# A change to a kernel

A Trainium2 kernel in Tile for eight cores. Each change is traced through the code before it is run; then its result is given, and at the end why.

## The inputs

From the reference program:

~~~python
D_MODEL = 2048
BATCH = 1
SEQ = 256
DEPTH = 1
HEAD_DIM = 128
A_Q_HEADS = 8
A_KV_HEADS = 2
A_WINDOW = 128
A_BLOCK = 128
B_HEADS = 8
GRID_W = 64
B_WIN_R = 8
B_WIN_C = 16
B_QBLK_R = 8
B_QBLK_C = 16
D_FF = 5632
MACARON_W = 0.5
RMS_EPS = 1e-6
NEG_INF = -1e30
A_Q_W = A_Q_HEADS * HEAD_DIM
A_KV_W = A_KV_HEADS * HEAD_DIM
B_W = B_HEADS * HEAD_DIM
IN_PROJ_W = A_Q_W + 2 * A_KV_W + 3 * B_W + 2 * D_MODEL
kernel_name = "hybrid_window_gqa_natten2d_macaron"
_drawn_inputs = setup_float32
def setup_float32(seed: int = 0) -> dict:
    key = jax.random.key(0)
    ks = jax.random.split(key, 20)
    f32 = jnp.float32
    def w(k, shape, fan_in):
        return jax.random.normal(k, shape, f32) * (fan_in ** -0.5)
    def gain(k):
        return 1.0 + 0.05 * jax.random.normal(k, (DEPTH, D_MODEL), f32)
    return {
        "x": jax.random.normal(ks[0], (BATCH, SEQ, D_MODEL), f32),
        "ffn1_pre_g": gain(ks[1]),
        "ffn1_w_in": w(ks[2], (DEPTH, D_MODEL, 2 * D_FF), D_MODEL),
        "ffn1_w_out": w(ks[3], (DEPTH, D_FF, D_MODEL), D_FF),
        "ffn1_post_g": gain(ks[4]),
        "mix_pre_g": gain(ks[5]),
        "w_in": w(ks[6], (DEPTH, D_MODEL, IN_PROJ_W), D_MODEL),
        "b_gate": 0.01 * jax.random.normal(ks[7], (DEPTH, 2 * D_MODEL), f32),
        "sink_a": jax.random.normal(ks[8], (DEPTH, A_Q_HEADS), f32),
        "rpb_b": 0.02 * jax.random.normal(ks[9], (DEPTH, B_HEADS, 2 * B_WIN_R - 1, 2 * B_WIN_C - 1), f32),
        "w_up_a": w(ks[10], (DEPTH, A_Q_W, D_MODEL), A_Q_W),
        "w_up_b": w(ks[11], (DEPTH, B_W, D_MODEL), B_W),
        "w_out": w(ks[12], (DEPTH, D_MODEL, D_MODEL), D_MODEL),
        "mix_post_g": gain(ks[13]),
        "ffn2_pre_g": gain(ks[14]),
        "ffn2_w_in": w(ks[15], (DEPTH, D_MODEL, 2 * D_FF), D_MODEL),
        "ffn2_w_out": w(ks[16], (DEPTH, D_FF, D_MODEL), D_FF),
        "ffn2_post_g": gain(ks[17]),
    }
def setup_float32(seed=0):
    import zlib
    import numpy as np
    out = dict(_drawn_inputs(seed))
    spreads = {}
    factors = {'b_gate': 8.0, 'rpb_b': 6.602, 'ffn2_post_g': 3.582}
    for name, (base, spread) in spreads.items():
        noise = np.random.default_rng([zlib.crc32(name.encode()), seed]).standard_normal(out[name].shape)
        drawn = base * np.exp(spread * noise) if base else spread * noise
        out[name] = __import__('jax').numpy.asarray(drawn.astype(out[name].dtype))
    for name, factor in factors.items():
        out[name] = (out[name] * factor).astype(out[name].dtype)
    return out
def setup_inputs():
    return {k: jnp.asarray(v).astype(jnp.bfloat16) for k, v in setup_float32(0).items()}
~~~

## The kernel

This version passes the check below. Parts that the changes do not touch are left out, as marked.

~~~python
import numpy as np
import ml_dtypes
import concourse.bass as bass
from concourse import mybir
BF = mybir.dt.bfloat16
F32 = mybir.dt.float32
ACT = mybir.ActivationFunctionType
ALU = mybir.AluOpType
AX = mybir.AxisListType
NCORE = 8
D = 2048
KC = 16
FSH = 704
EPS = 1e-6
NEG = -1e30
SCALE = 128 ** -0.5
SYNC = mybir.DependencyInfo(mybir.DependencyClass.Sync, mybir.DependencyReason.DATA)
def input_shard_spec():
# ... lines 19 to 25 stand in the diff
    }
def _tables():
    p = np.arange(128)
    ident = np.eye(128, dtype=np.float32)
    anti = ident[::-1].copy()
    sel = (p[:, None] % 16 == np.arange(16)[None, :]).astype(np.float32)
    ones = np.full((128, 128), 1.0 / D, np.float32)
    const = np.concatenate([ident, anti, sel, ones], axis=1)
    q = np.arange(256)
    qc = q % 64
    cs = np.clip(qc - 8, 0, 48)
    valid = (qc[None, :] >= cs[:, None]) & (qc[None, :] < cs[:, None] + 16)
# ... lines 38 to 41 left out
    per = []
    for c in range(8):
        tabs = []
        for s in range(2):
            if c < 4:
                h = 2 * c + s
                tabs.append(rev(np.where(d <= 128, -(2.0 ** -(h + 1)) * d, NEG)))
            else:
                tabs.append(rev(mb))
# ... lines 51 to 56 left out
        per.append(np.concatenate([tab, oh, fl], axis=1))
    per = np.concatenate(per, axis=0)
    return const.astype(ml_dtypes.bfloat16), per.astype(ml_dtypes.bfloat16)
def kernel(tc, ins, outs):
    with tc.sbuf_pool(name="wp", bufs=1) as wp, tc.sbuf_pool(name="ap", bufs=1) as ap, \
            tc.psum_pool(name="ps", bufs=8) as pp:
        with tc.manual_schedule():
            _body(tc, ins, outs, wp, ap, pp)
def _body(tc, ins, outs, wp, ap, pp):
# ... lines 66 to 69 left out
    per_d = nc.inline_tensor(per_np, name="core_tab")
    rpb_pad = nc.dram_tensor("rpb_pad", [14, 128], BF)
    mm = nc.tensor.matmul
    V, S = nc.vector, nc.scalar
    def bank(dt=F32):
        return pp.tile([128, 512 if dt == F32 else 1024], dt, name="bank", tag="bank")
    def st(shape, dt, name, tag=None):
        return ap.tile(shape, dt, name=name, tag=tag or name)
    pid = nc.sync.partition_id()
    xs = []
    for j in range(2):
        xt = st([128, 2, 1024], BF, f"x{j}")
        xs += [xt[:, :, 0:512], xt[:, :, 512:1024]]
    rs_recv = [st([128, 4, 512], BF, f"rs{h}") for h in range(2)]
    u2t = [st([128, 8, KC, 16], BF, f"u2_{h}") for h in range(2)]
    r2b = [st([128, 8, 16], F32, f"r2b_{h}") for h in range(2)]
    r3b = [st([128, 8, 16], F32, f"r3b_{h}") for h in range(2)]
# ... lines 87 to 94 stand in the diff
        def xfer(out_ap, in_ap, **kw):
            s = next(sem_iter)
            inc = cc.remote_dma_broadcast_einops(out_ap, in_ap, remote_sem=s, **kw)
            cc.wait_inc(s, inc, acquire=[out_ap])
        wlog = []
        def wdma(out_, in_, depth=4, after=None):
            d = nc.sync.dma_start(out=out_, in_=in_)
            if len(wlog) >= depth:
                tc.add_manual_dep(d.ins, wlog[-depth].ins.name, SYNC, reason="depth")
            if after is not None:
                tc.add_manual_dep(d.ins, after.ins.name, SYNC, reason="after")
            wlog.append(d)
        x = ins["x"][0].rearrange("(t p) d -> p t d", p=128)
        def win_loader(w):
            v = ins[w][0].rearrange("(c p) (two f) -> p c two f", p=128, two=2)
            tiles = []
            def load(c, **kw):
                t = wp.tile([128, 2 * FSH], BF, name=f"win{c}", tag=f"win{c}")
# ... lines 113 to 156 stand in the diff
        g0 = st([16, 128], BF, "g0")
# ... lines 158 to 164 stand in the diff
        wtile = st([128, 512], BF, "wtile", "P0")
        V.memset(wtile[:], 0.0)
        onesf = st([128, 128], F32, "onesf")
        V.memset(onesf[:], 1.0)
        dum = st([128, 1], F32, "dum")
        V.memset(dum[:], 1.0)
        def table(func):
            S.activation(dum[:], dum[:], func)
        table(ACT.Sqrt)
        gpid = nc.gpsimd.partition_id()
        gn = st([128, 128], BF, "gn")
        V.memset(gn[:], 0.0)
        for i, g in enumerate(["ffn1_post_g", "mix_pre_g", "mix_post_g", "ffn2_pre_g", "ffn2_post_g"]):
            nc.gpsimd.dma_start(out=gn[i * 16:(i + 1) * 16, :], in_=ins[g][0, :].rearrange("(c p) -> c p", p=128))
        bg = ins["b_gate"][0, :].rearrange("(a f) -> a f", a=2)
        for a in range(2):
# ... lines 181 to 186 stand in the diff
        V.memset(pad[:], 0.0)
        for s in range(2):
            nc.gpsimd.dma_start(out=pad[7 * s:7 * s + 7, 48:79],
                                in_=ins["rpb_b"][0, bass.ds(g4 * 2 + s, 1), 4:11, :].rearrange("a r c -> (a r) c"))
        nc.gpsimd.dma_start(out=rpb_pad[:, :], in_=pad[:])
        biasb = st([128, 2, 2, 256], BF, "biasb")
        for s in range(2):
            for T in range(2):
                for a in range(2):
                    src = bass.AP(rpb_pad, (7 * s + 2 - 2 * T + a) * 128, [[1, 64], [128, 4], [1, 64]])
                    nc.gpsimd.dma_start(out=biasb[a * 64:(a + 1) * 64, s, T, :].rearrange("p (r k) -> p r k", r=4), in_=src)
        wb = bank()
        for i in range(9):
            mm(wb[:], lhsT=wtile[:, 0:128], rhs=wtile[:], start=True, stop=True)
        gps0 = bank(BF)
        nc.tensor.transpose(gps0[:, 0:16], g0[:], ident[0:16, 0:16])
        gt0 = st([128, 16], F32, "gt0")
        V.tensor_copy(gt0[:], gps0[:, 0:16])
        u1t = [st([128, 8, 256], BF, f"u1_{i}", f"part{i}") for i in range(2)]
        u1 = [u1t[c // 8][:, c % 8, :] for c in range(KC)]
        def xpose(j):
            tp = bank(BF)
            for k in range(4):
                for t in range(2):
                    nc.tensor.transpose(tp[:, k * 256 + t * 128: k * 256 + (t + 1) * 128],
                                        xs[j][:, t, k * 128:(k + 1) * 128], ident)
            for k in range(4):
                c = j * 4 + k
                src = tp[:, k * 256:(k + 1) * 256]
                if k % 2 == 0:
                    V.tensor_scalar(u1[c], src, gt0[:, c:c + 1], None, ALU.mult)
                else:
                    S.activation(u1[c], src, ACT.Copy, scale=gt0[:, c:c + 1])
        prs = [bank() for _ in range(5)]
        def in1(c, i):
            for a in range(2):
# ... lines 223 to 233 stand in the diff
        nc.tensor.transpose(gps[:, 0:128], gn[:], ident)
        gt = st([128, 84], F32, "gt")
        V.tensor_copy(gt[:], gps[:, 0:84])
        def gain(i):
            return gt[:, i * 16:(i + 1) * 16]
        def ex(g):
            return g.unsqueeze(2).to_broadcast([128, 16, 16])
        gh = st([128, 3, 16], F32, "gh")
        gg = st([128, 2, 16], F32, "gg")
        for i, (post, wgt) in enumerate([(0, 0.5), (2, 1.0), (4, 0.5)]):
            V.tensor_scalar(gh[:, i, :], gain(post), wgt, None, ALU.mult)
        for i, pre in enumerate([1, 3]):
            V.tensor_tensor(gg[:, i, :], gh[:, i, :], gain(pre), ALU.mult)
# ... lines 247 to 253 stand in the diff
        ss = st([128, 2], F32, "ss")
        V.tensor_reduce(ss[:], ssq[:], AX.X, ALU.add)
        rt0 = st([128, 2], F32, "rt0")
        S.activation(rt0[:], ss[:], ACT.Sqrt, bias=epst[:], scale=1.0 / D)
        table(ACT.Silu)
        r0 = st([128, 2], F32, "r0")
        V.reciprocal(r0[:], rt0[:])
        dg = st([128, 2, 128], F32, "dg")
        for t in range(2):
            V.tensor_scalar(dg[:, t, :], ident, r0[:, t:t + 1], None, ALU.mult)
        fl = st([128, 4], F32, "fl")
        V.tensor_copy(fl[:], per[:, 1040:1044])
        V.scalar_tensor_tensor(biasb[:].rearrange("p s t k -> p (s t k)"), biasb[:].rearrange("p s t k -> p (s t k)"),
# ... lines 267 to 299 stand in the diff
            for c in range(KC):
                o = t * 256 + c * 16
# ... lines 302 to 321 stand in the diff
            else:
# ... lines 323 to 328 stand in the diff
            for c in range(KC):
                mm(b[:, c * 16:(c + 1) * 16], lhsT=rv[:, c // 4, (c % 4) * 128:(c % 4 + 1) * 128], rhs=sel, start=True, stop=True)
            F3 = b[:, 0:256].rearrange("p (c t) -> p c t", c=16)
            sq = st([128, 256], BF, "sq", f"sq{half}")
# ... lines 333 to 342 stand in the diff
                for c in range(KC):
                    mm(s[:, 0:16], lhsT=onesd, rhs=sqt[:, c * 16:(c + 1) * 16], start=(c == 0), stop=(c == KC - 1))
                rt = st([128, 16], F32, "rt", f"rt{nm}{half}")
                S.activation(rt[:], s[:, 0:16], ACT.Sqrt, bias=epst[:])
                r = st([128, 16], F32, "r", f"r{nm}{half}")
                V.reciprocal(r[:], rt[:])
# ... lines 349 to 360 stand in the diff
            marks["us", half, stage] = V.tensor_tensor(us[:], fg[:], xg[half][:], ALU.add)
            xfer(ud[half], us[:], repeat="R p c t -> S p R c t")
            V.tensor_tensor(fh[:], F3, ex(gh[:, stage, :]), ALU.mult)
            V.tensor_tensor(fh[:], fh[:], rb, ALU.mult)
# ... lines 365 to 376 stand in the diff
            except StopIteration:
                pass
        def run(fs):
            for f in fs:
# ... lines 381 to 402 stand in the diff
        q = st([128, 2, 256], BF, "q")
        k = st([128, 2, 256], BF, "k")
# ... lines 405 to 440 stand in the diff
            for s in range(2):
                nc.tensor.transpose(b[:, s * 128:(s + 1) * 128], vT[:, s, :], ident)
            S.activation(v[:, half, :, :].rearrange("p a b -> p (a b)"), b[:, 0:256], ACT.Copy)
        tg = st([128, 2, 2, 256], BF, "tg", "tt")
        th = st([128, 2, 2, 256], F32, "th", "x0")
        gb_ = {}
        def gates(half, a, m):
            if m == 0:
                gb_[half, a] = bank()
            b = gb_[half, a]
            for c in range(KC):
                mm(b[:, m * 128:(m + 1) * 128], lhsT=wg[:, a, c, m * 128:(m + 1) * 128], rhs=u2[half][:, :, c, :],
                   start=(c == 0), stop=(c == KC - 1))
# ... lines 454 to 526 stand in the diff
            b = bank()
# ... lines 528 to 536 stand in the diff
        def mix_out(half):
            part = st([128, 4, 512], BF, "part", f"part{half}")
            for j in range(4):
                b = bank()
                for kt in range(2):
# ... lines 542 to 631 stand in the diff
~~~

## The check

Each version is built for the chip and then run in the instruction-level simulator with its race detector on. The run must end, and the outputs must be finite and agree with the reference within bounds. A version can fail by a data race, a semaphore race, a deadlock, NaN or inf, wrong values, a read of memory that it has not written, or a refusal by the build. The simulator fills memory that was never written with NaN and refuses most reads of bytes that still belong to an earlier tile. Tile gives a tile its slot at its first write; tiles of one tag take their slots in the order in which the code first writes them, while other ready work may be reordered; a deadlock over slots is found when the kernel is built.

## Change 1, to the kernel above

~~~diff
--- before.py
+++ after.py
@@ -19,7 +19,7 @@
     c8 = ("core_a", "core_b", "hbm")
     return {
         "ffn1_w_out": (None, c8, None),
-        "ffn2_w_out": (None, c8, None),
+        "ffn2_w_out": (None, None, c8),
         "w_out": (None, c8, None),
         "w_up_a": (None, None, c8),
         "w_up_b": (None, None, c8),
@@ -87,8 +87,12 @@
     att = [st([128, 8, 256], BF, f"att{i}") for i in range(2)]
     u3 = [a[:].rearrange("p r (c t) -> p r c t", c=KC) for a in att]
     u2 = [u[:] for u in u2t]
-    fins = [u[:].rearrange("p a b c -> p (a b c)") for u in u2t]
-    shared = [t[:] for t in (*rs_recv, *u2t, *r2b, *r3b, *att)]
+    fins = [u[:].rearrange("p r c t -> p r (c t)") for u in u2t]
+    hnat = [r[:].rearrange("p a b -> p (a b)") for r in rs_recv]
+    sqr = [st([128, 8, 2], F32, f"sqr{h}") for h in range(2)]
+    wqkv = wp.tile([128, 3, KC, 256], BF, name="wqkv")
+    hall = wqkv[:].rearrange("p a c f -> p (a c f)").rearrange("p (h r k t) -> p h r k t", h=2, r=8, k=6)
+    shared = [t[:] for t in (*rs_recv, *u2t, *r2b, *r3b, *att, *sqr, wqkv)]
     coll = tc.collective(replica_groups=[list(range(NCORE))], shared_outs=shared, sems=60)
     with coll as cc:
         sem_iter = iter(cc.sems)
@@ -113,44 +117,40 @@
                 tiles.append(t)
                 wdma(t[:].rearrange("p (a f) -> p a f", a=2), v[:, c, :, bass.ds(pid * FSH, FSH)], **kw)
             return tiles, load
-        def load_wo(w, **kw):
-            w = ins[w]
-            t5 = wp.tile([128, D], BF, name="wo5", tag="wo5")
-            wdma(t5[64:128, :], w[0, 0:64, :], **kw)
-            tiles = []
-            for j in range(4):
-                t = wp.tile([128, 5, 512], BF, name=f"wo{j}", tag=f"wo{j}")
-                wdma(t[:], w[0, 64:704, j * 512:(j + 1) * 512].rearrange("(k p) f -> p k f", p=128), **kw)
-                tiles.append(t)
-            return tiles, t5
+        wo5 = wp.tile([128, D], BF, name="wo5")
+        nc.gpsimd.memset(wo5[0:64, :], 0.0)
+        wo = [wp.tile([128, 5, 512], BF, name=f"wo{j}") for j in range(4)]
         w1, load1 = win_loader("ffn1_w_in")
+        for j, cs in enumerate([(0, 1), (2, 3, 4), (5, 6, 7), range(8, KC)]):
+            wdma(xs[j], x[:, :, j * 512:(j + 1) * 512])
+            for c in cs:
+                load1(c)
+        w1_last = wlog[-1]
+        w = ins["ffn1_w_out"]
+        wdma(wo5[64:128, :], w[0, 0:64, :])
         for j in range(4):
-            wdma(xs[j], x[:, :, j * 512:(j + 1) * 512])
-            load1(j)
-        for c in range(4, KC):
-            load1(c)
-        wo1 = load_wo("ffn1_w_out")
+            wdma(wo[j][:], w[0, 64:704, j * 512:(j + 1) * 512].rearrange("(k p) f -> p k f", p=128))
         wm = ins["w_in"][0].rearrange("(c p) f -> p c f", p=128)
         b4 = pid // 4
         rel = b4 * (pid % 4)
-        wqkv = wp.tile([128, 3, KC, 256], BF, name="wqkv")
         for i, off in enumerate([pid * 256 + b4 * 512, b4 * 1536 + rel * 256 + 1024, b4 * 2304 + rel * 256 + 1280]):
-            for hh in range(2):
-                wdma(wqkv[:, i, hh * 8:(hh + 1) * 8, :], wm[:, hh * 8:(hh + 1) * 8, bass.ds(off, 256)], depth=3)
+            for hh in range(4):
+                wdma(wqkv[:, i, hh * 4:(hh + 1) * 4, :], wm[:, hh * 4:(hh + 1) * 4, bass.ds(off, 256)])
         wg = wp.tile([128, 2, KC, 256], BF, name="wg")
         wup = wp.tile([128, 2, 8, 256], BF, name="wup")
         wout = wp.tile([128, 2, D], BF, name="wout")
         def load_gates(after):
             for i, off in enumerate([4608, 6656]):
-                for hh in range(2):
-                    wdma(wg[:, i, hh * 8:(hh + 1) * 8, :], wm[:, hh * 8:(hh + 1) * 8, bass.ds(pid * 256 + off, 256)], depth=3, after=after)
+                for hh in range(4):
+                    wdma(wg[:, i, hh * 4:(hh + 1) * 4, :], wm[:, hh * 4:(hh + 1) * 4, bass.ds(pid * 256 + off, 256)], after=after)
         def load_up():
             for i, n in enumerate(["w_up_a", "w_up_b"]):
-                wdma(wup[:, i, :, :], ins[n][0].rearrange("(h p) f -> p h f", p=128), depth=3)
+                for hh in range(2):
+                    wdma(wup[:, i, hh * 4:(hh + 1) * 4, :], ins[n][0].rearrange("(h p) f -> p h f", p=128)[:, hh * 4:(hh + 1) * 4, :])
             for i in range(2):
-                wdma(wout[:, i, :], ins["w_out"][0, i * 128:(i + 1) * 128, :], depth=3)
+                for hh in range(2):
+                    wdma(wout[:, i, hh * 1024:(hh + 1) * 1024], ins["w_out"][0, i * 128:(i + 1) * 128, hh * 1024:(hh + 1) * 1024])
         w2, load2 = win_loader("ffn2_w_in")
-        spid = S.partition_id()
         cst = st([128, 400], BF, "cst")
         S.dma_start(out=cst[:, 0:128], in_=const_d[:, 0:128])
         ident, anti, sel, onesd = cst[:, 0:128], cst[:, 128:256], cst[:, 256:272], cst[:, 272:400]
@@ -158,7 +158,6 @@
         S.dma_start(out=g0[:], in_=ins["ffn1_pre_g"][0, :].rearrange("(c p) -> c p", p=128))
         S.dma_start(out=cst[:, 128:400], in_=const_d[:, 128:400])
         per = st([128, 1044], BF, "per")
-        S.dma_start(out=per[:], in_=per_d[bass.ds(spid * 128, 128), :])
         tab, onehot = per[:, 0:1024], per[:, 1024:1040]
         epst = st([128, 1], F32, "epst")
         V.memset(epst[:], EPS)
@@ -181,6 +180,10 @@
             nc.gpsimd.dma_start(out=gn[80 + 2 * a:82 + 2 * a, :],
                                 in_=bg[a, bass.ds(gpid * 256, 256)].rearrange("(c p) -> c p", p=128))
         g4 = gpid % 4
+        d = nc.gpsimd.dma_start(out=per[:], in_=per_d[bass.ds(gpid * 128, 128), :])
+        tc.add_manual_dep(d.ins, w1_last.ins.name, SYNC, reason="later")
+        gp = st([128, 256], BF, "gp")
+        nc.gpsimd.dma_start(out=gp[:], in_=ins["ffn2_post_g"][0, bass.ds(gpid * 256, 256)].partition_broadcast(128))
         sink0 = st([128, 2], BF, "sink0")
         nc.gpsimd.dma_start(out=sink0[:], in_=ins["sink_a"][0, bass.ds(g4 * 2, 2)].partition_broadcast(128))
         pad = st([14, 128], BF, "pad")
@@ -223,11 +226,11 @@
                 o = i * 128 if a == 0 else 768 + i * 128
                 mm(prs[i][:, a * 256:(a + 1) * 256], lhsT=w1[c][:, o:o + 128], rhs=u1[c],
                    start=(c == 0 and a == 0), stop=(c == KC - 1), skip_group_check=True)
-        K1 = 10
+        K1 = 13
         xpose(0)
         for c in range(K1):
-            if c in (0, 2, 5):
-                xpose({0: 1, 2: 2, 5: 3}[c])
+            if c in (1, 4, 7):
+                xpose({1: 1, 4: 2, 7: 3}[c])
             for i in range(5):
                 in1(c, i)
         gps = bank(BF)
@@ -247,7 +250,7 @@
         hb = st([128, 4], F32, "hb")
         V.tensor_scalar(hb[:], gt[:, 80:84], 0.5, None, ALU.mult)
         ssq = st([128, 2, 4], F32, "ssq")
-        junk = st([128, 512], BF, "junk")
+        junk = st([128, 512], BF, "junk", "P1")
         for t in range(2):
             for j in range(4):
                 S.activation(junk[:], xs[j][:, t, :], ACT.Square, accum_out=ssq[:, t, j:j + 1])
@@ -267,33 +270,34 @@
                                fl[:, 0:1], tab, ALU.mult, ALU.add)
         sink = st([128, 2], F32, "sink")
         V.tensor_scalar(sink[:], sink0[:], fl[:, 1:2], fl[:, 2:3], ALU.mult, ALU.add)
-        mx = bank()
-        for c in range(KC):
-            mm(mx[:, 0:256], lhsT=w1[c][:, 640:768], rhs=u1[c], start=(c == 0), stop=(c == KC - 1))
         rps = bank()
         mm(rps[:, 0:256], lhsT=onesf[:], rhs=dg[:].rearrange("p a b -> p (a b)"), start=True, stop=True)
         r0b = st([128, 256], F32, "r0b")
         V.tensor_copy(r0b[:], rps[:, 0:256])
         t1 = st([128, 11, 256], BF, "t1", "tt")
         s1 = st([128, 6, 256], BF, "s1", "ss_")
-        h1 = st([128, 6, 256], BF, "h1", "hh")
-        V.tensor_tensor(t1[:, 0, :], mx[:, 0:256], r0b[:], ALU.mult)
-        S.activation(s1[64:128, 5, :], t1[0:64, 0, :], ACT.Silu)
+        hh = st([128, 6, 256], BF, "hh")
+        V.memset(hh[0:64, 0, :], 0.0)
         def glu1(i):
             V.tensor_tensor(t1[:, 1 + 2 * i:3 + 2 * i, :], prs[i][:].rearrange("p (a n) -> p a n", a=2),
                             r0b[:].unsqueeze(1).to_broadcast([128, 2, 256]), ALU.mult)
             S.activation(s1[64:128, i, :], t1[0:64, 1 + 2 * i, :], ACT.Silu)
             S.activation(s1[0:64, i + 1, :], t1[64:128, 1 + 2 * i, :], ACT.Silu)
-            if i == 0:
-                V.tensor_tensor(h1[64:128, 0, :], s1[64:128, 0, :], t1[64:128, 0, :], ALU.mult)
-            else:
-                V.tensor_tensor(h1[:, i, :], s1[:, i, :], t1[:, 2 * i, :], ALU.mult)
+            if i > 0:
+                V.tensor_tensor(hh[:, i, :], s1[:, i, :], t1[:, 2 * i, :], ALU.mult)
             if i == 4:
-                V.tensor_tensor(h1[:, 5, :], s1[:, 5, :], t1[:, 10, :], ALU.mult)
+                V.tensor_tensor(hh[:, 5, :], s1[:, 5, :], t1[:, 10, :], ALU.mult)
         for i in range(5):
             for c in range(K1, KC):
                 in1(c, i)
             glu1(i)
+            if i == 0:
+                mx = bank()
+                for c in range(KC):
+                    mm(mx[:, 0:256], lhsT=w1[c][:, 640:768], rhs=u1[c], start=(c == 0), stop=(c == KC - 1))
+                V.tensor_tensor(t1[:, 0, :], mx[:, 0:256], r0b[:], ALU.mult)
+                S.activation(s1[64:128, 5, :], t1[0:64, 0, :], ACT.Silu)
+                V.tensor_tensor(hh[64:128, 0, :], s1[64:128, 0, :], t1[64:128, 0, :], ALU.mult)
         table(ACT.Sqrt)
         xo = bank()
         for t in range(2):
@@ -302,20 +306,18 @@
                 mm(xo[:, o:o + 16], lhsT=xs[c // 4][:, t, (c % 4) * 128:(c % 4 + 1) * 128], rhs=onehot, start=True, stop=True)
         resid = [st([128, KC, 16], F32, f"resid{t}") for t in range(2)]
         xg = [st([128, KC, 16], F32, f"xg{t}") for t in range(2)]
-        def own_x():
-            for t in range(2):
-                V.tensor_copy(resid[t][:].rearrange("p c t -> p (c t)"), xo[:, t * 256:(t + 1) * 256])
-                V.tensor_tensor(xg[t][:], resid[t][:], ex(gain(1)), ALU.mult)
-        def out_mms(h, wo, half, j):
+        for t in range(2):
+            V.tensor_copy(resid[t][:].rearrange("p c t -> p (c t)"), xo[:, t * 256:(t + 1) * 256])
+            V.tensor_tensor(xg[t][:], resid[t][:], ex(gain(1)), ALU.mult)
+        def out_mms(half, j):
             b = bank()
             sl = slice(half * 128, (half + 1) * 128)
-            tiles, t5 = wo
-            fs = [lambda: mm(b[:], lhsT=h[64:128, 0, sl], rhs=t5[64:128, j * 512:(j + 1) * 512], start=True, stop=False)]
-            for k in range(5):
-                fs.append(lambda k=k: mm(b[:], lhsT=h[:, k + 1, sl], rhs=tiles[j][:, k, :], start=False, stop=(k == 4)))
-            return b, fs
+            def f(k):
+                w = wo5[:, j * 512:(j + 1) * 512] if k == 0 else wo[j][:, k - 1, :]
+                return lambda: mm(b[:], lhsT=hh[:, k, sl], rhs=w, start=(k == 0), stop=(k == 5))
+            return b, [f(k) for k in range(6)]
         def evac_send(b, part, half, j, scale=None):
-            if j % 2 == 0:
+            if j % 2 == 1:
                 S.activation(part[:, j, :], b[:], ACT.Copy, **({} if scale is None else {"scale": scale}))
             elif scale is None:
                 V.tensor_copy(part[:, j, :], b[:])
@@ -323,6 +325,7 @@
                 V.tensor_scalar(part[:, j, :], b[:], scale, None, ALU.mult)
             xfer(rs_recv[half][:, j, :], part[:, j, :], rearrange="R (S p) f -> S (R p) f")
         marks = {}
+        hbf = st([128, KC, 2, 16], BF, "hbf")
         def rs_norm(half, stage, nxt):
             rv = rs_recv[half]
             b = bank()
@@ -333,10 +336,7 @@
             S.activation(sq[:], b[:, 0:256], ACT.Square)
             fh = st([128, 16, 16], F32, "fh", f"fh{half}")
             fg = st([128, 16, 16], F32, "fg", f"fg{half}")
-            if nxt is not None:
-                V.tensor_tensor(fg[:], F3, ex(gg[:, stage, :]), ALU.mult)
-            else:
-                V.tensor_tensor(fh[:], F3, ex(gh[:, stage, :]), ALU.mult)
+            V.tensor_tensor(fg[:], F3, ex(gg[:, stage, :]), ALU.mult)
             yield
             def stat(sqt, nm):
                 s = bank()
@@ -349,12 +349,6 @@
                 return r
             r1 = stat(sq, "a")
             rb = r1[:].unsqueeze(1).to_broadcast([128, 16, 16])
-            if nxt is None:
-                V.tensor_tensor(fh[:], fh[:], rb, ALU.mult)
-                y = st([128, 16, 16], BF, "y", f"us{half}")
-                V.tensor_tensor(y[:], fh[:], resid[half][:], ALU.add)
-                marks["y", half] = y
-                return
             ud, rd, nextpre = nxt
             V.tensor_tensor(fg[:], fg[:], rb, ALU.mult)
             us = st([128, 16, 16], BF, "us", f"us{half}")
@@ -365,12 +359,14 @@
             h = resid[half]
             V.tensor_tensor(h[:], fh[:], h[:], ALU.add)
             sq2 = st([128, 256], BF, "sq2", f"sq{half}")
+            yield
             S.activation(sq2[:], h[:].rearrange("p c t -> p (c t)"), ACT.Square)
-            yield
             r2 = stat(sq2, "b")
             xfer(rd[half][:], r2[:], repeat="R p t -> S p R t")
             if nextpre is not None:
                 V.tensor_tensor(xg[half][:], h[:], ex(gain(nextpre)), ALU.mult)
+            else:
+                V.tensor_copy(hbf[:, :, half, :], h[:])
         def step(g):
             try:
                 next(g)
@@ -381,22 +377,22 @@
                 f()
         parts = [st([128, 4, 512], BF, "part", f"part{h}") for h in range(2)]
         for j in range(4):
-            b, fs = out_mms(h1, wo1, 0, j)
+            b, fs = out_mms(0, j)
             run(fs)
             evac_send(b, parts[0], 0, j)
-        own_x()
         nA = rs_norm(0, 0, (u2, r2b, 3))
         nB = rs_norm(1, 0, (u2, r2b, 3))
         for j in range(4):
-            b, fs = out_mms(h1, wo1, 1, j)
+            b, fs = out_mms(1, j)
             run(fs[0:2])
             if j == 1:
                 step(nA)
             run(fs[2:6])
+            if j == 1:
+                step(nA)
             evac_send(b, parts[1], 1, j)
-            if j == 1 or j == 2:
+            if j == 2:
                 step(nA)
-        load_gates(marks["us", 0, 0])
         vpid = V.partition_id()
         sel1 = (vpid + 6) // 8
         sels = [sel1 * (1 - vpid // 4), sel1]
@@ -405,36 +401,25 @@
         v = st([128, 2, 2, 128], BF, "v")
         def proj(half, i, s, b, o):
             for c in range(KC):
-                mm(b[:, o:o + 128], lhsT=wqkv[:, i, c, s * 128:(s + 1) * 128], rhs=u2[half][:, :, c, :],
+                marks["proj"] = mm(b[:, o:o + 128], lhsT=wqkv[:, i, c, s * 128:(s + 1) * 128], rhs=u2[half][:, :, c, :],
                    start=(c == 0), stop=(c == KC - 1))
-        def qkv(half, n):
+        def rfl(r, half):
+            return r[half][:].rearrange("p r t -> p (r t)")
+        rq = [st([128, 128], F32, f"rq{half}", f"osb{half}") for half in range(2)]
+        def q_evac(half, b):
             sl = slice(half * 128, (half + 1) * 128)
-            b = bank()
-            proj(half, 0, 0, b, 0)
-            proj(half, 0, 1, b, 128)
-            if n:
-                step(n)
-            proj(half, 1, 0, b, 256)
-            if n:
-                step(n)
-            proj(half, 1, 1, b, 384)
-            rflat = r2b[half][:].rearrange("p r t -> p (r t)")
-            rq = st([128, 128], F32, "rq", f"rq{half}")
-            V.tensor_scalar(rq[:], rflat, SCALE, None, ALU.mult)
+            V.tensor_scalar(rq[half][:], rfl(r2b, half), SCALE, None, ALU.mult)
             V.tensor_tensor(q[:, :, sl], b[:, 0:256].rearrange("p (a n) -> p a n", a=2),
-                            rq[:].unsqueeze(1).to_broadcast([128, 2, 128]), ALU.mult)
-            for s in range(2):
-                V.tensor_tensor(k[:, s, sl], b[:, 256:512].rearrange("p (a n) -> p a n", a=2)[:, bass.ds(sels[s], 1), :],
-                                rflat.unsqueeze(1), ALU.mult)
-            b = bank()
-            proj(half, 2, 0, b, 0)
-            proj(half, 2, 1, b, 128)
-            if n:
-                step(n)
+                            rq[half][:].unsqueeze(1).to_broadcast([128, 2, 128]), ALU.mult)
+        def kv_evac(half, b):
+            sl = slice(half * 128, (half + 1) * 128)
             vT = st([128, 2, 128], BF, "vT", f"vT{half}")
-            for s in range(2):
-                V.tensor_tensor(vT[:, s:s + 1, :], b[:, 0:256].rearrange("p (a n) -> p a n", a=2)[:, bass.ds(sels[s], 1), :],
-                                rflat.unsqueeze(1), ALU.mult)
+            rf = rfl(r2b, half).unsqueeze(1)
+            for s in range(2):
+                V.tensor_tensor(k[:, s, sl], b[:, 0:256].rearrange("p (a n) -> p a n", a=2)[:, bass.ds(sels[s], 1), :], rf, ALU.mult)
+            for s in range(2):
+                V.tensor_tensor(vT[:, s:s + 1, :], b[:, 256:512].rearrange("p (a n) -> p a n", a=2)[:, bass.ds(sels[s], 1), :],
+                                rf, ALU.mult)
             return vT
         def vtrans(half, vT):
             b = bank(BF)
@@ -454,73 +439,53 @@
             if m == 1:
                 sl = slice(half * 128, (half + 1) * 128)
                 V.tensor_tensor(tg[:, a, :, sl], b[:, 0:256].rearrange("p (m n) -> p m n", m=2),
-                                r2b[half][:].rearrange("p r t -> p (r t)").unsqueeze(1).to_broadcast([128, 2, 128]), ALU.mult)
-        def gate_tanh(a):
-            for m in range(2):
-                S.activation(th[:, a, m, :], tg[:, a, m, :], ACT.Tanh, bias=hb[:, 2 * a + m:2 * a + m + 1], scale=0.5)
-        vTA = qkv(0, nB)
-        table(ACT.Exp)
-        load_up()
-        for c in range(6):
-            load2(c, depth=3)
-        vtrans(0, vTA)
-        vTB = qkv(1, None)
-        gates(0, 0, 0)
-        def scores(s):
+                                rfl(r2b, half).unsqueeze(1).to_broadcast([128, 2, 128]), ALU.mult)
+        def gate_tanh(half):
+            sl = slice(half * 128, (half + 1) * 128)
+            for a in range(2):
+                for m in range(2):
+                    S.activation(th[:, a, m, sl], tg[:, a, m, sl], ACT.Tanh, bias=hb[:, 2 * a + m:2 * a + m + 1], scale=0.5)
+        nsink = st([128, 2], F32, "nsink")
+        V.tensor_scalar(nsink[:], sink[:], -1.0, None, ALU.mult)
+        def scores(T):
             b = bank()
-            for T in range(2):
-                o = b[:, T * 256:(T + 1) * 256]
+            for s in range(2):
+                o = b[:, s * 256:(s + 1) * 256]
                 mm(o, lhsT=anti, rhs=biasb[:, s, T, :], start=True, stop=False)
                 mm(o, lhsT=q[:, s, T * 128:(T + 1) * 128], rhs=k[:, s, :], start=False, stop=True)
-            nm = st([128, 2], F32, f"nm{s}")
-            V.tensor_reduce(nm[:], b[:].rearrange("p (t k) -> p t k", t=2), AX.X, ALU.max)
-            V.tensor_scalar(nm[:], nm[:], sink[:, s:s + 1], -1.0, ALU.max, ALU.mult)
-            P = st([128, 2, 256], BF, f"P{s}")
-            den = st([128, 2], F32, f"den{s}")
-            for T in range(2):
-                S.activation(P[:, T, :], b[:, T * 256:(T + 1) * 256], ACT.Exp, bias=nm[:, T:T + 1], accum_out=den[:, T:T + 1])
-            es = st([128, 2], F32, f"es{s}")
-            S.activation(es[:], nm[:], ACT.Exp, bias=sink[:, s:s + 1])
+            mx_ = st([128, 2], F32, f"mx{T}")
+            V.tensor_reduce(mx_[:], b[:].rearrange("p (s k) -> p s k", s=2), AX.X, ALU.max)
+            nm = st([128, 2], F32, f"nm{T}")
+            V.scalar_tensor_tensor(nm[:], mx_[:], -1.0, nsink[:], ALU.mult, ALU.min)
+            P = st([128, 2, 256], BF, f"P{T}")
+            den = st([128, 2], F32, f"den{T}")
+            es = st([128, 2], F32, f"es{T}")
+            for s in range(2):
+                S.activation(P[:, s, :], b[:, s * 256:(s + 1) * 256], ACT.Exp, bias=nm[:, s:s + 1], accum_out=den[:, s:s + 1])
+            V.tensor_tensor(es[:], nm[:], sink[:], ALU.add)
+            S.activation(es[:], es[:], ACT.Exp)
             V.tensor_tensor(den[:], den[:], es[:], ALU.add)
             V.reciprocal(den[:], den[:])
-            for T in range(2):
-                V.tensor_scalar(P[:, T, :], P[:, T, :], den[:, T:T + 1], None, ALU.mult)
+            for s in range(2):
+                V.tensor_scalar(P[:, s, :], P[:, s, :], den[:, s:s + 1], None, ALU.mult)
             return P
-        def ptrans(s, P):
+        def ptrans(T, P):
             b = bank(BF)
-            for kt in range(2):
-                for T in range(2):
-                    nc.tensor.transpose(b[:, kt * 256 + T * 128: kt * 256 + (T + 1) * 128], P[:, T, kt * 128:(kt + 1) * 128], ident)
-            PT = st([128, 2, 256], BF, f"PT{s}", ["dg", "r0b"][s])
-            V.tensor_copy(PT[:].rearrange("p a b -> p (a b)"), b[:, 0:512])
+            for s in range(2):
+                for kt in range(2):
+                    nc.tensor.transpose(b[:, (2 * s + kt) * 128:(2 * s + kt + 1) * 128], P[:, s, kt * 128:(kt + 1) * 128], ident)
+            PT = st([128, 2, 2, 128], BF, f"PT{T}", ["dg", "r0b"][T])
+            V.tensor_copy(PT[:].rearrange("p a b c -> p (a b c)"), b[:, 0:512])
             return PT
-        def pv(s, PT):
+        def pv(T, PT):
             b = bank()
-            for kt in range(2):
-                mm(b[:, 0:256], lhsT=v[:, kt, s, :], rhs=PT[:, kt, :], start=(kt == 0), stop=(kt == 1))
-            osb = st([128, 256], BF, f"osb{s}")
-            marks["osb", s] = S.activation(osb[:], b[:, 0:256], ACT.Copy)
-            xfer(att[s][:], osb[:], repeat="R p n -> S p R n")
-        P0 = scores(0)
-        vtrans(1, vTB)
-        P1 = scores(1)
-        gates(0, 0, 1)
-        gates(0, 1, 0)
-        gates(0, 1, 1)
-        PT0 = ptrans(0, P0)
-        gates(1, 0, 0)
-        PT1 = ptrans(1, P1)
-        pv(0, PT0)
-        gates(1, 0, 1)
-        pv(1, PT1)
-        gate_tanh(0)
-        gates(1, 1, 0)
-        gates(1, 1, 1)
-        gate_tanh(1)
-        table(ACT.Sqrt)
-        for c in range(6, KC):
-            load2(c, depth=3, after=marks["osb", 1])
-        mT = st([128, 2, 256], BF, "mT")
+            for s in range(2):
+                for kt in range(2):
+                    mm(b[:, s * 128:(s + 1) * 128], lhsT=v[:, kt, s, :], rhs=PT[:, s, kt, :], start=(kt == 0), stop=(kt == 1))
+            osb = st([128, 256], BF, f"osb{T}")
+            marks["osb", T] = S.activation(osb[:], b[:, 0:256], ACT.Copy)
+            xfer(att[T][:], osb[:], repeat="R p n -> S p R n")
+        mT = st([128, 2, 256], BF, "mT", "ss_")
         gy = st([128, 2, 2, 256], F32, "gy", "x1")
         def up(half):
             sl = slice(half * 128, (half + 1) * 128)
@@ -528,9 +493,9 @@
             for a in range(2):
                 for m in range(2):
                     for i in range(8):
-                        s, hp = i // 4, i % 4
-                        mm(b[:, (2 * a + m) * 128:(2 * a + m + 1) * 128], lhsT=wup[:, a, 2 * hp + s, m * 128:(m + 1) * 128],
-                           rhs=att[s][:, 4 * a + hp, sl], start=(i == 0), stop=(i == 7))
+                        hp, s = i // 2, i % 2
+                        mm(b[:, (2 * a + m) * 128:(2 * a + m + 1) * 128], lhsT=wup[:, a, i, m * 128:(m + 1) * 128],
+                           rhs=att[half][:, 4 * a + hp, s * 128:(s + 1) * 128], start=(i == 0), stop=(i == 7))
                 V.scalar_tensor_tensor(gy[:, a, :, sl], th[:, a, :, sl], 1.0,
                                        b[:, a * 256:(a + 1) * 256].rearrange("p (m n) -> p m n", m=2), ALU.add, ALU.mult)
             V.tensor_tensor(mT[:, :, sl], gy[:, 0, :, sl], gy[:, 1, :, sl], ALU.add)
@@ -542,90 +507,170 @@
                     mm(b[:], lhsT=mT[:, kt, half * 128:(half + 1) * 128], rhs=wout[:, kt, j * 512:(j + 1) * 512],
                        start=(kt == 0), stop=(kt == 1))
                 evac_send(b, part, half, j, scale=0.5)
+        b = bank()
+        for s in range(2):
+            proj(0, 0, s, b, s * 128)
+            if s == 0:
+                load_gates(marks["proj"])
+        step(nB)
+        q_evac(0, b)
+        b = bank()
+        proj(0, 1, 0, b, 0)
+        step(nB)
+        proj(0, 1, 1, b, 128)
+        proj(0, 2, 0, b, 256)
+        proj(0, 2, 1, b, 384)
+        vTA = kv_evac(0, b)
+        step(nB)
+        table(ACT.Exp)
+        load_up()
+        for c in range(6):
+            load2(c, depth=3)
+        vtrans(0, vTA)
+        gates(0, 0, 0)
+        b = bank()
+        for i in range(2):
+            for s in range(2):
+                proj(1, 1 + i, s, b, (2 * i + s) * 128)
+        vTB = kv_evac(1, b)
+        b = bank()
+        proj(1, 0, 0, b, 0)
+        P0 = scores(0)
+        proj(1, 0, 1, b, 128)
+        q_evac(1, b)
+        vtrans(1, vTB)
+        gates(0, 0, 1)
+        P1 = scores(1)
+        PT0 = ptrans(0, P0)
+        gates(0, 1, 0)
+        pv(0, PT0)
+        PT1 = ptrans(1, P1)
+        gates(0, 1, 1)
+        gate_tanh(0)
+        pv(1, PT1)
+        for c in range(6, KC):
+            load2(c, depth=3)
+        gates(1, 0, 0)
         up(0)
-        up(1)
+        table(ACT.Sqrt)
         mix_out(0)
-        mix_out(1)
         nA = rs_norm(0, 1, (u3, r3b, None))
         nB = rs_norm(1, 1, (u3, r3b, None))
+        gates(1, 0, 1)
+        gates(1, 1, 0)
         step(nA)
+        gates(1, 1, 1)
         step(nA)
-        step(nB)
+        table(ACT.Exp)
+        gate_tanh(1)
+        table(ACT.Sqrt)
+        up(1)
+        mix_out(1)
         step(nA)
-        step(nB)
-        step(nB)
-        table(ACT.Silu)
-        wo2 = load_wo("ffn2_w_out", after=marks["us", 1, 1], depth=3)
-        h2 = st([128, 6, 256], BF, "h2", "hh")
+        wv = ins["ffn2_w_out"][0].rearrange("(r f) n -> r f n", r=8)
+        w5 = wo5[:].rearrange("p (r n) -> p r n", r=8)
+        wdma(w5[64:128], wv[:, 0:64, :].rearrange("r p n -> p r n"), depth=3)
+        wo_ = [wo[r // 2][:].rearrange("p k f -> p (k f)")[:, (r % 2) * 1280:(r % 2 + 1) * 1280].rearrange("p (k n) -> p k n", k=5)
+               for r in range(8)]
+        for r in range(8):
+            wdma(wo_[r], wv[r, 64:704, :].rearrange("(k p) n -> p k n", p=128), depth=3)
         t2 = st([128, 2, 11, 128], BF, "t2", "tt")
         s2 = st([128, 2, 6, 128], BF, "s2", "ss_")
+        groups = [(0, 4), (4, 8), (8, 11)]
         def lw2(c, n):
             o = 640 if n == 0 else ((n - 1) // 2 * 128 if n % 2 else 768 + (n - 2) // 2 * 128)
             return w2[c][:, o:o + 128]
-        def in2(half):
+        def glu2(half, g, b):
+            lo, hi = groups[g]
+            n = hi - lo
             sl = slice(half * 128, (half + 1) * 128)
             t, s = t2[:, half], s2[:, half]
-            rflat = r3b[half][:].rearrange("p r t -> p (r t)")
-            for g, (lo, hi) in enumerate([(0, 4), (4, 8), (8, 11)]):
-                b = bank()
-                n = hi - lo
-                if half == 0 and g == 0:
-                    for c in range(KC):
-                        for i in range(n):
-                            mm(b[:, i * 128:(i + 1) * 128], lhsT=lw2(c, lo + i), rhs=u3[half][:, :, c, :],
-                               start=(c == 0 and i == 0), stop=(c == KC - 1), skip_group_check=True)
-                else:
-                    for i in range(n):
-                        for c in range(KC):
-                            mm(b[:, i * 128:(i + 1) * 128], lhsT=lw2(c, lo + i), rhs=u3[half][:, :, c, :],
-                               start=(c == 0), stop=(c == KC - 1))
-                V.tensor_tensor(t[:, lo:hi, :], b[:, 0:n * 128].rearrange("p (a n) -> p a n", a=n),
-                                rflat.unsqueeze(1).to_broadcast([128, n, 128]), ALU.mult)
-                gs = [[0, 1], [2, 3], [4]][g]
-                if g == 0:
-                    S.activation(s[64:128, 5, :], t[0:64, 0, :], ACT.Silu)
-                for i in gs:
-                    S.activation(s[64:128, i, :], t[0:64, 1 + 2 * i, :], ACT.Silu)
-                    S.activation(s[0:64, i + 1, :], t[64:128, 1 + 2 * i, :], ACT.Silu)
-                if g == 0:
-                    V.tensor_tensor(h2[64:128, 0, sl], s[64:128, 0, :], t[64:128, 0, :], ALU.mult)
-                for kk in [[1], [2, 3], [4, 5]][g]:
-                    V.tensor_tensor(h2[:, kk, sl], s[:, kk, :], t[:, 2 * kk, :], ALU.mult)
-        in2(0)
-        in2(1)
+            V.tensor_tensor(t[:, lo:hi, :], b[:, 0:n * 128].rearrange("p (a n) -> p a n", a=n),
+                            rfl(r3b, half).unsqueeze(1).to_broadcast([128, n, 128]), ALU.mult)
+            if g == 0:
+                S.activation(s[64:128, 5, :], t[0:64, 0, :], ACT.Silu)
+            for i in [[0, 1], [2, 3], [4]][g]:
+                S.activation(s[64:128, i, :], t[0:64, 1 + 2 * i, :], ACT.Silu)
+                S.activation(s[0:64, i + 1, :], t[64:128, 1 + 2 * i, :], ACT.Silu)
+            if g == 0:
+                V.tensor_tensor(hh[64:128, 0, sl], s[64:128, 0, :], t[64:128, 0, :], ALU.mult)
+            ks = [[1], [2, 3], [4, 5]][g]
+            for kk in ks:
+                V.tensor_tensor(hh[:, kk, sl], s[:, kk, :], t[:, 2 * kk, :], ALU.mult)
+            k0 = 0 if g == 0 else ks[0]
+            xfer(hall[:, half, :, k0:ks[-1] + 1, :], hh[:, k0:ks[-1] + 1, sl], repeat="R p k t -> S p R k t")
+        bs = [bank() for _ in groups]
+        for c in range(KC):
+            for n in range(11):
+                mm(bs[n // 4][:, (n % 4) * 128:(n % 4 + 1) * 128], lhsT=lw2(c, n), rhs=u3[0][:, :, c, :],
+                   start=(c == 0 and n % 4 == 0), stop=(c == KC - 1), skip_group_check=True)
+            if c in (2, 4, 7):
+                step(nB)
+            if c == 7:
+                table(ACT.Silu)
+        for g in range(3):
+            glu2(0, g, bs[g])
+        tps = [bank(BF) for _ in range(2)]
+        for g, (lo, hi) in enumerate(groups):
+            b = bank()
+            for i in range(hi - lo):
+                for c in range(KC):
+                    mm(b[:, i * 128:(i + 1) * 128], lhsT=lw2(c, lo + i), rhs=u3[1][:, :, c, :],
+                       start=(c == 0), stop=(c == KC - 1))
+            glu2(1, g, b)
+            if g == 0:
+                hn = st([32, D], BF, "hn", "part0")
+                for c in range(KC):
+                    nc.tensor.transpose(tps[c // 8][0:32, (c % 8) * 128:(c % 8 + 1) * 128],
+                                        hbf[:, c, :, :].rearrange("p a t -> p (a t)"), ident)
+                S.activation(hn[:, 0:1024], tps[0][0:32, :], ACT.Copy)
+                S.activation(hn[:, 1024:2048], tps[1][0:32, :], ACT.Copy)
+            if g == 1:
+                for half in range(2):
+                    xfer(hnat[half], hn[half * 16:(half + 1) * 16, :], repeat="R p f -> S (R p) f")
         table(ACT.Sqrt)
-        parts = [st([128, 4, 512], BF, "part", f"part{h}") for h in range(2)]
-        for j in range(4):
-            b, fs = out_mms(h2, wo2, 0, j)
-            run(fs)
-            evac_send(b, parts[0], 0, j)
-        nA = rs_norm(0, 2, None)
-        nB = rs_norm(1, 2, None)
-        def finish(half, g):
-            y = marks["y", half]
-            if g == 0:
-                marks["yn", half] = st([16, D], BF, "yn", f"part{half}")
-            yn = marks["yn", half]
-            tp = bank(BF)
-            for c8 in range(8):
-                nc.tensor.transpose(tp[0:16, c8 * 128:(c8 + 1) * 128], y[:, g * 8 + c8, :], ident)
-            S.activation(yn[:, g * 1024:g * 1024 + 512], tp[0:16, 0:512], ACT.Copy)
-            V.tensor_copy(yn[:, g * 1024 + 512:(g + 1) * 1024], tp[0:16, 512:1024])
-            xfer(fins[half][:, g * 1024:(g + 1) * 1024], yn[:, g * 1024:(g + 1) * 1024], repeat="R p f -> S (R p) f")
-            nc.sync.dma_start(out=out[0, half * 128:(half + 1) * 128, g * 1024:(g + 1) * 1024],
-                              in_=fins[half][:, g * 1024:(g + 1) * 1024])
-        for j in range(4):
-            b, fs = out_mms(h2, wo2, 1, j)
-            run(fs[0:2])
-            if j == 1:
-                step(nA)
-            run(fs[2:6])
-            evac_send(b, parts[1], 1, j)
-            if j == 1:
-                step(nA)
-            if j >= 2:
-                finish(0, j - 2)
-        step(nB)
-        step(nB)
-        finish(1, 0)
-        finish(1, 1)
+        eps4 = st([128, 1], F32, "eps4")
+        V.memset(eps4[:], 4 * EPS)
+        fgs = [st([128, 256], BF, f"fgs{h}", f"P{h}") for h in range(2)]
+        ssl = [st([128, 2], F32, f"ssl{h}") for h in range(2)]
+        sjunk = st([128, 256], BF, "sjunk", "osb0")
+        V.memset(ssl[0][:], 0.0)
+        def w2o(r, k, lo, hi):
+            return w5[:, r, lo:hi] if k == 0 else wo_[r][:, k - 1, lo:hi]
+        def out2(half, lo, hi):
+            b = bank()
+            for k in range(6):
+                for r in range(8):
+                    mm(b[:, lo:hi], lhsT=hall[:, half, r, k, :], rhs=w2o(r, k, lo, hi),
+                       start=(k == 0 and r == 0), stop=(k == 5 and r == 7))
+            S.activation(sjunk[:, lo:hi], b[:, lo:hi], ACT.Square, accum_out=ssl[half][:, lo // 128:lo // 128 + 1])
+            V.tensor_tensor(fgs[half][:, lo:hi], b[:, lo:hi], gp[:, lo:hi], ALU.mult)
+            xfer(fins[half][:, :, lo:hi], fgs[half][:, lo:hi], repeat="R p f -> S p R f")
+            if hi == 256:
+                xfer(sqr[half][:], ssl[half][:], repeat="R p f -> S p R f")
+        def finish(half):
+            s = st([128, 1], F32, f"fs{half}")
+            V.tensor_reduce(s[:], sqr[half][:].rearrange("p a b -> p (a b)"), AX.X, ALU.add)
+            rt = st([128, 1], F32, f"frt{half}")
+            S.activation(rt[:], s[:], ACT.Sqrt, bias=eps4[:], scale=4.0 / D)
+            r = st([128, 1], F32, f"fr{half}")
+            V.reciprocal(r[:], rt[:])
+            y = st([128, D], BF, f"y{half}", f"x{half}")
+            F = fins[half].rearrange("p r f -> p (r f)")
+            tmp = st([128, 1024], BF, f"ft{half}", ["part1", "per"][half])
+            S.activation(tmp[:, 0:512], F[:, 1024:1536], ACT.Copy, scale=r[:])
+            S.activation(tmp[:, 512:1024], F[:, 1536:2048], ACT.Copy, scale=r[:])
+            o = out[0, half * 128:(half + 1) * 128, :]
+            for i in range(2):
+                q_ = slice(i * 512, (i + 1) * 512)
+                V.scalar_tensor_tensor(y[:, q_], F[:, q_], r[:], hnat[half][:, q_], ALU.mult, ALU.add)
+                nc.sync.dma_start(out=o[:, q_], in_=y[:, q_])
+            for i in range(2):
+                q_ = slice(1024 + i * 512, 1536 + i * 512)
+                V.tensor_tensor(y[:, q_], tmp[:, i * 512:(i + 1) * 512], hnat[half][:, q_], ALU.add)
+                nc.sync.dma_start(out=o[:, q_], in_=y[:, q_])
+        out2(0, 0, 256)
+        out2(1, 0, 128)
+        finish(0)
+        out2(1, 128, 256)
+        finish(1)
~~~

### Trace

1. Hunks, in order.
 - `ffn2_w_out` is sharded by columns: each core now holds [5632, 256].
 - `fins` becomes [128, 8, 256] over `u2t`. `hnat` views `rs_recv`, `hall` views `wqkv`, `sqr` is new, and `shared` gains `sqr` and `wqkv`.
 - `wo5`/`wo` become single tiles. The loads are split into smaller pieces, and `per` moves to the gpsimd queue.
 - `gp` is new. `K1` is 13 and the `xpose` points move. `junk` moves to tag P1.
 - `hh` replaces `h1`/`h2`, with rows 0:64 of slot 0 zeroed. `mx` comes after `glu1(0)`.
 - `rs_norm` loses its last-stage branch, gains `hbf`, and its second yield moves.
 - Attention is split by query half T instead of head s. `att`, `osb`, `PT`, `mT`, `rq` are re-laid.
 - FFN2 gathers `hh` into `hall`, computes 256 output columns per core, gathers `fins`/`sqr`, and `finish` writes all tokens.

2. First FFN. `xpose(0)` gives u1[0..3]. `if c in (1, 4, 7)` gives 4..7 before c=4, 8..11 before c=8, 12..15 before c=12, so each exists in time. Banks: five `prs` stay open to `glu1`, leaving three slots for `tp`, `gps`, `rps`. `mx` comes after `glu1(0)` has read `prs[0]`, so it needs no ninth slot. `hh[64:128, 0, :]` needs s1[64:128, 0], written by `glu1(0)` just above. s1[64:128, 5] is written there too, before its use at i=4.

3. Does the k=0 product over all 128 rows read unwritten bytes? `nc.gpsimd.memset(wo5[0:64, :], 0.0)` and `V.memset(hh[0:64, 0, :], 0.0)` fill both top halves. The second load, `w5[64:128]`, and the second GLU write, `hh[64:128, 0, sl]`, leave them zero. Zero times zero; no NaN.

4. Generators. A `rs_norm` takes three steps: to the first yield, to the yield after `sq2`, to the end. Stage 0 nA: twice at j==1, once at j==2. nB: after the Q projection, inside K, after `kv_evac`. Stage 1 nA: three; nB: c = 2, 4, 7. All four finish, so both r2b, both r3b and both halves of `hbf` are written before their readers in the program.

5. Attention by T. `scores(0)` reads q columns 0:128 and k for all 256 keys. `kv_evac(1, b)` stands before it, and `vtrans(1, vTB)` before `pv(0, PT0)`. nm = min(-mx, -sink) = -max(mx, sink), and es = exp(nm + sink), as before. PT[:, s, kt, :] is key by query and matches v[:, kt, s, :]. `osb` is (s, 128 tokens). `up` with i = 2hp + s reads att[half][:, 4a+hp, s*128..] against wup row block i. For i=5: hp=2, s=1, head 5, which is core 2's second head. The indices agree.

6. `u3` overwrites `att`: can a peer still be reading it? u3[0] leaves after rs_recv[0] has arrived from every core. Each core's `mix_out(0)` needs mT half 0, which consumes every att[0] read of `up(0)`. The same holds for half 1 through `mix_out(1)`. Because att is now split by T, `up(1)` does not touch att[0]. Ordered.

7. `hall` lies over `wqkv`, and peers write it. Sizes: 3·16·256 = 12288 = 2·8·6·128. The last reader is `proj(1, 0, 1, b, 128)`, issued on TensorE before `pv(0)`; the Trainium skill's TensorE page states that matmuls start and complete in program order. `pv(0)` feeds the att[0] send. A peer's first `hall` send needs u3[0] from all cores, which needs rs_recv[0] from all, which needs att[0] from all. So every core's wqkv reads lie before it.

8. `hnat` over `rs_recv`. The send of `hn` follows transposes on TensorE behind the half-1 group-0 matmuls, which need u3[1] from all cores. A core sends u3[1] only after reading rs_recv[1], and its rs_recv[0] reads are earlier still. `fins` over `u2t`: its last readers are the half-1 gates, ahead on TensorE of the in2 matmuls that feed `hall`, and out2 waits for all of `hall`. Both chains hold.

9. FFN2 numbers. `bs`: start only at c=0, n%4==0. The PSUM page says this clears the bank's bits without clearing data, so n%4 = 1..3 overwrite at c=0 and then add. Three banks plus nB's one and a `stat` bank is five; `tps` and `b` come after. Groups: kk=1 uses t[2]; kk=2,3 use 4,6; kk=4,5 use 8,10, each inside its own or an earlier group. Sends carry k 0..1, 2..3, 4..5: all six slots of hall.

10. `wo_[r]`: 2·1280 = 2560 = 5·512 elements, two ranks per tile. `wv` has f=704: rows 0:64 go to w5, 64:704 to five chunks, matching hh's k order. The loads wait on the `out_mms` readers of the same tiles under Tile tracking. `out2` accumulates 48 matmuls in one bank, starting at k=r=0 and stopping at k=5, r=7.

11. Only `ssl[0]` is zeroed; is ssl[1] read unwritten? `out2(1, 0, 128)` writes column 0 and `out2(1, 128, 256)` column 1, before `if hi == 256` sends. For half 0, column 0 is written by lo=0 and column 1 holds the zero. Closed.

12. Value of the tail: r = 1/sqrt(4s/D + 4eps) = 0.5/sqrt(s/D + eps), and F already holds gp, so y = h + 0.5·norm·g. F runs r*256+f, the global feature. `hn` partitions are a*16+t, and receivers place rank R's 16 rows at R*16, the token order of the reduce-scatter. The BF16 rounding of h and F is small.

13. Tags. P0/P1: wtile/junk, P, fgs. osb0: rq 512 B, osb 512 B, sjunk. x0/x1: th/gy, then y at 4096 B. part0: hn; part1 and per: ft. ss_: s1, mT, s2. Each successor is first written after the last use of the one before it in program order, so no slot cycle shows. Space: junk, mT and rq free 3072 B; hbf 1024, gp 512 and small tiles add about 2 KiB, a net shrink.

14. Semaphores: 8 + 4 + 2 + 8 + 4 + 6 + 2 + 5 = 39 of 60, one per transfer. The new waits (`per` on `w1_last`, `load_gates` on the first projection) point to instructions earlier in the code. Operands: GpSimd gets only SBUF, and no VectorE op has two PSUM inputs.

15. Weighing: no fault was found on the printed lines. The riskiest access is the remote write of `hall` over `wqkv`; the att[0] send after `pv(0)`, issued behind the last `proj`, closes it. A pass is expected, with residual doubt in the new cross-core aliases.

Verdict before the run: it passes the check (chance of passing: 82 in 100).

### Result

The version passed the check.

## Why change 1 passed

A near version was refused by the build:

~~~text
ValueError: Not enough space for pool "ap" with 97.3125 kb per partition, max_allocated=0 in MemoryType.SB. There was 83.84375 kb per partition left
Pool allocated at kernel.py:75
~~~

From that version to this one:

~~~diff
--- before.py
+++ after.py
@@ -251,5 +251,5 @@
         V.tensor_scalar(hb[:], gt[:, 80:84], 0.5, None, ALU.mult)
         ssq = st([128, 2, 4], F32, "ssq")
-        junk = st([128, 512], BF, "junk")
+        junk = st([128, 512], BF, "junk", "P1")
         for t in range(2):
             for j in range(4):
@@ -406,5 +406,5 @@
         def rfl(r, half):
             return r[half][:].rearrange("p r t -> p (r t)")
-        rq = [st([128, 128], F32, f"rq{half}") for half in range(2)]
+        rq = [st([128, 128], F32, f"rq{half}", f"osb{half}") for half in range(2)]
         def q_evac(half, b):
             sl = slice(half * 128, (half + 1) * 128)
@@ -486,5 +486,5 @@
             marks["osb", T] = S.activation(osb[:], b[:, 0:256], ACT.Copy)
             xfer(att[T][:], osb[:], repeat="R p n -> S p R n")
-        mT = st([128, 2, 256], BF, "mT")
+        mT = st([128, 2, 256], BF, "mT", "ss_")
         gy = st([128, 2, 2, 256], F32, "gy", "x1")
         def up(half):
@@ -656,7 +656,7 @@
             r = st([128, 1], F32, f"fr{half}")
             V.reciprocal(r[:], rt[:])
-            y = st([128, D], BF, f"y{half}", f"us_y{half}")
+            y = st([128, D], BF, f"y{half}", f"x{half}")
             F = fins[half].rearrange("p r f -> p (r f)")
-            tmp = st([128, 1024], BF, f"ft{half}")
+            tmp = st([128, 1024], BF, f"ft{half}", ["part1", "per"][half])
             S.activation(tmp[:, 0:512], F[:, 1024:1536], ACT.Copy, scale=r[:])
             S.activation(tmp[:, 512:1024], F[:, 1536:2048], ACT.Copy, scale=r[:])
~~~

The place where the change could most easily break is the SBUF space of pool "ap". In this pool (`bufs=1`) tiles of one tag share a slot sized to the largest, so a tile with its own tag adds its whole size.

In the near version `junk` (1024 B), two `rq` (512 B each), `mT` (1024 B), two `y` (4096 B each) and two `tmp` (2048 B each) owned slots: 15360 B, or 15 KiB. The message gives 97.3125 kb needed and 83.84375 kb left, an excess of 13.46875. Taking 15 away gives 82.3125, leaving 1.53125 kb.

The hunk with `f"x{half}"` and `["part1", "per"][half]` saves 12 KiB, too little alone; `junk`, `rq` and `mT` supply the other 3.

No host slot grows: P1 holds 1024 B, `osb` 512, `ss_` 3072, `x0`/`x1` 4096, `part1` 4096, `per` 2088. Each former tenant's last use also precedes its successor's first write in the code: `th` and `gy` end in `up(1)`, `y` starts in `finish`; `q_evac(0, b)` precedes `pv(0, PT0)`. So sharing creates no slot cycle. The sharing rule is Tile's, the budget the message's.

The trace in hindsight. The forecast was right. Step 13 decided it: it names the tags that the repair borrows (of the two `osb` tags only `osb0`), and its net shrink recounts (3072 B freed against `hbf` 1024, `gp` 512 and small tiles). It formed no pool total; the message supplies that.

Step 8 is false in "out2 waits for all of `hall`": `out2(0, 0, 256)` reads only `hall[:, half, ...]` with half 0, that is 6 of the 12 slots per rank. The order still holds, since the half-0 FFN2 matmuls already stand after `gates(1, 1, 1)` on TensorE.

The 39 transfers of step 14 recount. The pass settles, for the simulator, the aliases `hall` over `wqkv`, `hnat` over `rs_recv` and `fins` over `u2t`; a chip run is not run.

To carry over. When a change adds tiles late in a kernel near its SBUF limit, sum the bytes of each tile that has its own tag, times its `bufs`, and for each borrowed tag check that the slot does not grow and that its former tenant's last use precedes the new first write.
